# A change to a kernel

A Trainium2 kernel in Tile. Each change is traced through the code before it is run; then its result is given, and at the end why.

## The inputs

From the reference program:

~~~python
D_MODEL = 1024
BATCH = 1
SEQ = 512
DEPTH = 1
GMLP_WIDTH = 512
GMLP_GROUPS = 8
GMLP_HEAD = GMLP_WIDTH // GMLP_GROUPS
CHUNK = 128
S5_WIDTH = 256
S5_GROUP_CH = 16
S5_GROUPS = S5_WIDTH // S5_GROUP_CH
S5_STATE = 64
P_TOTAL = 2 * GMLP_WIDTH + S5_WIDTH + 2 * D_MODEL
N_EXPERTS = 16
CAPACITY_FACTOR = 2
EXPERT_FF = 2048
EPS = 1e-6
D_MIX = D_MODEL
D_LRU = D_MIX // 2
LRU_HEADS = 8
LRU_HEAD_DIM = D_LRU // LRU_HEADS
LRU_CONV = 4
LRU_C = 8.0
D_RET = D_MIX - D_LRU
RET_HEADS = 4
RET_HEAD_DIM = D_RET // RET_HEADS
RET_CHUNK = 128
ROPE_BASE = 10000.0
D_IN = 2 * D_LRU + 4 * D_RET
SPLITS = (D_LRU, 2 * D_LRU, 2 * D_LRU + D_RET, 2 * D_LRU + 2 * D_RET, 2 * D_LRU + 3 * D_RET)
D_FF = 3 * D_MODEL
FFN_CONV = 3
NORM_EPS = 1e-6
_drawn_inputs = setup_inputs
def setup_inputs(seed=0):
    out = dict(first_inputs(seed))
    for name, value in second_inputs(seed + 1).items():
        if name != "x":
            out[name + "_2"] = value
    return out
def setup_inputs(seed=0):
    import zlib
    import numpy as np
    out = dict(_drawn_inputs(seed))
    spreads = {}
    factors = {'b_gate': 5.367,
     'gmlp_ln_g': 4.205,
     'gmlp_ln_b': 3.741,
     's5_lam_re': 64.0,
     's5_b_re': 2.79,
     's5_b_im': 2.812,
     's5_c_im': 2.756,
     's5_b_glu': 8.0,
     'norm2_g': 2.862,
     'lru_gate_a_b_2': 29.639,
     'lru_gate_x_b_2': 8.0,
     'ret_norm_gain_2': 3.051,
     'ffn_conv_b_2': 4.537,
     'lru_norm_gain_2': 2.677}
    for name, (base, spread) in spreads.items():
        noise = np.random.default_rng([zlib.crc32(name.encode()), seed]).standard_normal(out[name].shape)
        drawn = base * np.exp(spread * noise) if base else spread * noise
        out[name] = __import__('jax').numpy.asarray(drawn.astype(out[name].dtype))
    for name, factor in factors.items():
        out[name] = (out[name] * factor).astype(out[name].dtype)
    return out
~~~

## The kernel

This version passes the check below. Parts that the changes do not touch are left out, as marked.

~~~python
import math
from contextlib import ExitStack
import numpy as np
import concourse.bass as bass
import concourse.tile as tile
from concourse import mybir
F32 = mybir.dt.float32
F32R = mybir.dt.float32r
I32 = mybir.dt.int32
AF = mybir.ActivationFunctionType
ALU = mybir.AluOpType
PSUM = bass.MemoryType.PSUM
P = 128
D = 1024
TOK = 512
NTT = TOK // P
KD = D // P
W2PI_INV = 1.0 / (2.0 * math.pi)
MAGIC = 12582912.0
def _split_const(v, bits, parts):
    out = []
    for _ in range(parts - 1):
# ... lines 23 to 25 left out
        out.append(h)
        v -= h
    out.append(float(np.float32(v)))
# ... lines 29 to 32 left out
class K:
# ... lines 34 to 42 left out
    def split(self, src, hi, lo, g=None):
        if g is None:
            self.nc.scalar.activation(hi, src, AF.Copy)
            self.nc.vector.tensor_tensor(lo, src, hi.bitcast(F32), op=ALU.subtract)
        else:
            self.nc.scalar.activation(hi, src, AF.Copy, scale=g)
            self.nc.vector.scalar_tensor_tensor(lo, src, g, hi.bitcast(F32), op0=ALU.mult, op1=ALU.subtract)
    def mm3(self, out, lh, ll, rh, rl, start, stop):
# ... lines 51 to 53 left out
        t.matmul(out, ll, rh, start=False, stop=stop)
    def cmul(self, eng, orr, oi, ar, ai, br, bi, t1, t2):
        eng.tensor_tensor(t1, ar, br, op=ALU.mult)
        eng.tensor_tensor(t2, ai, bi, op=ALU.mult)
        eng.tensor_tensor(orr, t1, t2, op=ALU.subtract)
        eng.tensor_tensor(t1, ar, bi, op=ALU.mult)
        eng.tensor_tensor(t2, ai, br, op=ALU.mult)
        eng.tensor_tensor(oi, t1, t2, op=ALU.add)
# ... lines 62 to 112 left out
    def s5_small(self, sp, tp, S):
# ... lines 114 to 117 left out
        sm = sp.tile([P, 14, 16], F32, name="s5sm")
# ... lines 119 to 126 left out
        sc = sp.tile([P, 2, 16], F32, name="s5sc")
# ... lines 128 to 146 left out
        tw = sp.tile([P, 2, 512], F32, name="s5tw")
        S["tw"] = tw
        tv = lambda q, m, c: tw[:, q, :m * c].rearrange("p (m c) -> p m c", m=m)
        pw = sp.tile([P, 2, 9, 16], F32, name="s5pw")
# ... lines 151 to 156 left out
        while m < 8:
# ... lines 158 to 162 left out
        self.s5_kc(sp, S, 0)
# ... lines 164 to 180 left out
        bb = sp.tile([P, 2, 16, 16], F32, name="s5bb")
        bf = lambda q: q[:, :, None].to_broadcast([P, 16, 16])
        self.cmul(v, bb[:, 0], bb[:, 1], bc[:, 0], bc[:, 1], bf(fr), bf(fi), tv(0, 16, 16), tv(1, 16, 16))
        bn = sp.tile([P, 16, 16], F32, name="s5bn")
# ... lines 185 to 187 left out
        w8 = sp.tile([P, 2, 16], F32, name="s5w8")
        w4 = sp.tile([P, 2, 16], F32, name="s5w4")
        self.cmul(v, w4[:, 0], w4[:, 1], c1, s1, c1, s1, t1, t2)
        self.cmul(v, w8[:, 0], w8[:, 1], w4[:, 0], w4[:, 1], w4[:, 0], w4[:, 1], t1, t2)
        self.cmul(v, w4[:, 0], w4[:, 1], w8[:, 0], w8[:, 1], w8[:, 0], w8[:, 1], t1, t2)
        renorm(w4[:, 0], w4[:, 1])
        R8 = sm[:, 12]
        v.tensor_tensor(R8, R1, R1, op=ALU.mult)
        v.tensor_tensor(R8, R8, R8, op=ALU.mult)
        v.tensor_tensor(R8, R8, R8, op=ALU.mult)
        S["w8"], S["R8"] = w4, R8
# ... lines 199 to 212 stand in the diff
            s = slice(8 * hf + 4 * d, 8 * hf + 4 * d + 4)
            st = 1 if d == 0 else -1
            gt1 = sp.tile([P, 4, 9, 16], F32, name="s5gt1")
            gt2 = sp.tile([P, 4, 9, 16], F32, name="s5gt2")
# ... lines 217 to 226 stand in the diff
        cb = lambda q: bb[:, q, s][:, :, None, :].to_broadcast([P, 4, 8, 16])
        self.cmul(eng, br[:, 0], br[:, 1], pb(0), pb(1), cb(0), cb(1), wt1, wt2)
        yield
        for q in range(2):
            pt = ps.tile([P, 4, P], F32, name="pt", tag="t")
            for j in range(4):
                nc.tensor.transpose(pt[:, j, :], br[:, q, j].rearrange("p t h -> p (t h)"), self.ident)
            nc.scalar.activation(S["bct"][:, hf, d, q], pt, AF.Copy)
        yield
    def s5_rot(self, S):
        v = self.nc.vector
        E, tw, dec = S["E"], S["tw"], S["dec"]
        v.tensor_copy(E[:, :, 0], S["w8"])
        tv = lambda q, m: tw[:, q, :m * 16].rearrange("p (m c) -> p m c", m=m)
        m = 1
        while m < 64:
            b = lambda q: E[:, q, m - 1:m].to_broadcast([P, m, 16])
            self.cmul(v, E[:, 0, m:2 * m], E[:, 1, m:2 * m],
                      E[:, 0, 0:m], E[:, 1, 0:m], b(0), b(1), tv(0, m), tv(1, m))
# ... lines 246 to 251 left out
    def s5_local(self, sp, ps, S, hf):
        nc = self.nc
        v = nc.vector
        gs = sp.tile([16, 2, 8, 8, 16], F32, name="s5gs", tag="gx")
        for d in range(2):
            pg = [ps.tile([P, 4, P], F32, name="pg%d" % q, tag="t") for q in range(2)]
            for j in range(4):
                a = 8 * hf + 4 * d + j
                for m, (bm, kk) in enumerate(((S["bb"][:, 0], S["kr"]), (S["bn"], S["ki"]))):
                    for g2 in range(2):
                        r = slice(g2 * 64, g2 * 64 + 64)
                        nc.tensor.matmul(pg[g2][0:16, j, :], bm[r, a, :], kk[r, a, d:d + 8, :],
                                         start=(m == 0), stop=(m == 1))
            for g2 in range(2):
                nc.scalar.activation(gs[:, d, g2::2].rearrange("p a t h -> p a (t h)"), pg[g2][0:16], AF.Copy)
            yield
        gc = slice(8 * hf, 8 * hf + 8)
        dsk = S["dsk"]
        eye = self.ident[0:16, None, 0:16].to_broadcast([16, 8, 16])
        v.tensor_tensor(dsk[:, gc], dsk[:, gc], eye, op=ALU.mult)
        v.tensor_tensor(gs[:, 0, :, 0, :], gs[:, 0, :, 0, :], gs[:, 1, :, 7, :], op=ALU.add)
        v.tensor_tensor(gs[:, 0, :, 0, :], gs[:, 0, :, 0, :], dsk[:, gc], op=ALU.add)
        for t in range(8):
            r = slice(16 * t, 16 * t + 16)
            nc.sync.dma_start(S["M"][r, gc, t:8, :], gs[:, 0, :, 0:8 - t, :])
            if t:
                nc.sync.dma_start(S["M"][r, gc, 0:t, :], gs[:, 1, :, 7 - t:7, :])
        yield
    def s5_run(self, sp, ps, S, s_c, yT, hf):
        nc = self.nc
        v = nc.vector
        U = sp.tile([P, 8, 64], F32, name="s5U", tag="br")
        pt = ps.tile([P, 8, 64], F32, name="pu", tag="t")
        for j in range(8):
            for th in range(2):
                nc.tensor.matmul(pt[th * 64:th * 64 + 64, j, :], s_c[:, 8 * hf + j].rearrange("c t h -> c (t h)"),
# ... lines 288 to 290 left out
        xr = sp.tile([P, 2, 2, 8, 64], F32, name="s5X", tag="gx")
        X, RT = xr[:, 0], xr[:, 1]
        T1, T2 = S["tw"][:, 0], S["tw"][:, 1]
        er = S["E"].rearrange("p q c a -> p q a c")
        r4 = lambda t: t.rearrange("p (a c) -> p a c", a=4)
        a1, a2, b1, b2 = r4(T1[:, :256]), r4(T1[:, 256:]), r4(T2[:, :256]), r4(T2[:, 256:])
        for d in range(2):
            V = []
            for q in range(2):
                pv = ps.tile([P, 4, 64], F32, name="pv", tag="t")
                for j in range(4):
                    for g2 in range(2):
                        r = slice(g2 * 64, g2 * 64 + 64)
                        nc.tensor.matmul(pv[r, j, :], S["bct"][:, hf, d, q, j, r], U[:, 2 * j + g2, :],
                                         start=True, stop=True)
                V.append(pv)
            yield
            s = slice(4 * d, 4 * d + 4)
            sa = slice(8 * hf + 4 * d, 8 * hf + 4 * d + 4)
            st = 1 if d == 0 else -1
            ec, es = er[:, 0, sa], er[:, 1, sa]
            v.tensor_tensor(a1, V[0][:, :, ::st], ec, op=ALU.mult)
            v.tensor_tensor(a2, V[1][:, :, ::st], es, op=ALU.mult)
            v.tensor_tensor(b1, V[1][:, :, ::st], ec, op=ALU.mult)
            v.tensor_tensor(b2, V[0][:, :, ::st], es, op=ALU.mult)
# ... lines 316 to 333 left out
        Y = sp.tile([P, 8, 4, 16], F32, name="s5Y", tag="s5gt1")
        pe = [ps.tile([P, 4, P], F32, name="py%d" % g2, tag="t") for g2 in range(2)]
        th_ = lambda t: t.rearrange("p t h -> p (t h)")
        for j in range(4):
            for g2 in range(2):
                r = slice(g2 * 64, g2 * 64 + 64)
                nc.tensor.matmul(pe[g2][r, j, :], U[:, 2 * j + g2, :], th_(S["M"][:, 8 * hf + 2 * j + g2]),
                                 start=True, stop=False)
            for n, (d, q) in enumerate(((0, 0), (0, 1), (1, 0), (1, 1))):
                a = 4 * d + j
                kk = S["kr"] if q == 0 else S["ki"]
                for g2 in range(2):
                    r = slice(g2 * 64, g2 * 64 + 64)
                    nc.tensor.matmul(pe[g2][r, j, :], RT[r, q, a, :], th_(kk[r, 8 * hf + a, 1 - d:9 - d, :]),
# ... lines 348 to 356 left out
        pr = slice(64 * hf, 64 * hf + 64)
        for hh in range(2):
            pt = ps.tile([P, 4, 2, 64], F32, name="pyt", tag="t")
            for j in range(4):
                nc.tensor.transpose(pt[0:64, j].rearrange("p a b -> p (a b)"),
                                    Y[:, 4 * hh + j].rearrange("p a h -> p (a h)"), self.ident)
            nc.scalar.activation(yv[pr, 4 * hh:4 * hh + 4], pt[0:64], AF.Gelu)
        yield
    def ring_tile(self, n=2048):
        p = self.rings[self.rn % len(self.rings)]
        self.rn += 1
        return p.tile([P, 2048], F32, name="wt%d" % self.rn, tag="w")[:, :n]
    def wload(self, src):
        a, b = [int(x) for x in src.shape[1:]]
# ... lines 371 to 379 stand in the diff
                sh = [int(x) for x in w.shape]
                m = int(np.prod(sh[1:]))
                hl = []
                for nm in ("wh", "wl"):
                    t = wp.tile([P, 512], F32R, name=nm, tag=nm, bufs=look + 1)[:, :m]
                    if len(sh) == 3:
                        t = t.rearrange("p (a b) -> p a b", a=sh[1])
                    hl.append(t)
                g = units[n][4] if len(units[n]) > 4 else None
                self.split(w, hl[0], hl[1], g)
                parts[n] = hl
        def start(n):
            if n < len(units) and units[n][0] is not None:
                units[n][0]()
        for n in range(load):
            start(n)
        for n in range(look):
            prep(n)
        for n, u in enumerate(units):
            start(n + load)
            prep(n + look)
            if u[2] is not None:
# ... lines 402 to 413 stand in the diff
    def block1(self):
        nc, i, tc = self.nc, self.i, self.tc
        v = nc.vector
        op = lambda st, name, bufs=1, **k: st.enter_context(tc.tile_pool(name=name, bufs=bufs, **k))
        stL, stR, stS, stM = ExitStack(), ExitStack(), ExitStack(), ExitStack()
        xp = self.xp
        wp = op(stL, "b1w")
        self.mp = op(stL, "b1m")
        tp = op(stL, "tmp", 2)
        psj = op(stL, "psj", 5, space=PSUM)
        pst = op(stL, "pst", 3, space=PSUM)
        ap = op(stR, "b1a", side="right")
        sp = op(stS, "s5", side="right")
        S = {}
# ... lines 428 to 437 stand in the diff
        S["bc"] = sp.tile([P, 4, 16, 16], F32, name="s5bc", tag="bc")
        nc.sync.dma_start(S["bc"], i["s5bc"].rearrange("p (a b c) -> p a b c", a=4, b=16))
        nc.sync.dma_start(self.ident, i["ident"])
        W = {}
        def ld(key, name, n, k):
            def f():
                W[key] = self.wload(i[name][n].rearrange("p (k n) -> p k n", k=k))
            return f
        ld("v0", "win", 1, 4)()
        x = xp.tile([P, NTT, D], F32, name="x0", tag="x")
        nc.sync.dma_start(x, i["x"].rearrange("(t p) d -> p t d", p=P))
        S["dsk"] = sp.tile([16, 16, 16], F32, name="s5dsk")
# ... lines 450 to 452 left out
        bs = ap.tile([P, 4, P], F32, name="bs")
        wgl = ap.tile([P, 2, 256], F32, name="wgl")
        self.s5_alloc(S)
        small = self.s5_small(sp, tp, S)
        next(small)
        xh = ap.tile([P, KD, TOK], F32R, name="xh")
        xl = ap.tile([P, KD, TOK], F32R, name="xl")
        pS = [(psj if j < 2 else pst).tile([P, 256], F32, name="ps%d" % j, tag="j" if j < 2 else "t") for j in range(4)]
# ... lines 461 to 467 stand in the diff
                for j in range(4):
                    self.mm3(pS[j], xh[:, k, j::4], xl[:, k, j::4], h, l, k == 0, k == KD - 1)
            def post():
                for j in range(4):
                    nc.scalar.activation(s_c[:, :, j, :], pS[j].rearrange("c (g h) -> c g h", g=16), AF.Copy)
            return (None, w, mm, post if k == KD - 1 else None)
        vu = xp.tile([P, 8, TOK], F32, name="vu", tag="x")
# ... lines 475 to 479 left out
        def v_unit(k):
            def mm(h, l):
                if k == 0:
                    pV.extend(psj.tile([P, 512], F32, name="pv%d" % t, tag="j") for t in range(NTT))
                for t in range(NTT):
                    ts = slice(t * P, (t + 1) * P)
                    self.mm3(pV[t], xh[:, k, ts], xl[:, k, ts], h, l, k == 0, k == KD - 1)
# ... lines 487 to 489 left out
            ldr = ld("v1", "win", 2, 4) if k == 4 else None
            return (ldr, lambda: W["v%d" % (k // 4)][:, k % 4], mm, post if k == KD - 1 else None)
        def cm_units(key, m, name, post, ldr=None, ps=None):
            box = []
            def unit(c):
                def mm(h, l):
                    if c == 0:
                        box.append(psj.tile([P, TOK], F32, name=name, tag="j"))
                    for k in range(4):
                        kk = 4 * c + k
                        self.mm3(box[0], h[:, k], l[:, k], xh[:, kk], xl[:, kk], kk == 0, kk == KD - 1)
                w = lambda: W[key][:, 4 * c:4 * c + 4, m * P:m * P + P]
                return (ldr if c == 0 else None, w, mm, (lambda: post(box[0])) if c else None)
            return [unit(0), unit(1)]
# ... lines 504 to 511 left out
        def bg_norm():
            for t in range(NTT):
                for hh in range(2):
                    junk = tp.tile([P, 512], F32, name="zz")
                    nc.scalar.activation(junk, x[:, t, hh * 512:hh * 512 + 512], AF.Square,
                                         accum_out=ss[:, t, hh:hh + 1])
# ... lines 518 to 520 left out
            self.rstd_v(tp, r1, s1, NTT, 1.0 / D, 1e-6, "r1")
            yield
            pb = pst.tile([P, TOK], F32, name="rb", tag="t")
# ... lines 524 to 550 left out
                v.tensor_scalar(s_c[:, :, j, :], s_c[:, :, j, :], rq[:, j:j + 1], None, op0=ALU.mult)
            yield
        yT = None
        def bg_early():
            yield from small
            tw = S["tw"]
            wt1 = tw[:, 0].rearrange("p (a t h) -> p a t h", a=4, t=8)
            wt2 = tw[:, 1].rearrange("p (a t h) -> p a t h", a=4, t=8)
# ... lines 559 to 578 stand in the diff
        units = [s_unit(k) for k in range(KD)] + [v_unit(k) for k in range(KD)]
        for m in range(4):
# ... lines 581 to 590 stand in the diff
            return f
        def g_units(m):
            out = []
            for ab in range(2):
                key = "g%d%d" % (m // 2, ab)
# ... lines 596 to 606 stand in the diff
                    nc.tensor.matmul(pz, wgl[:, k, m * P:(m + 1) * P], yT[:, k], start=(k == 0), stop=(k == 1))
                z = tp.tile([P, TOK], F32, name="zz")
                nc.scalar.activation(z, pz, AF.Sigmoid, bias=self.pc1[:, 24 + m:25 + m])
                yield
                v.tensor_tensor(z, z, yT[:, m], op=ALU.mult)
                self.split(z, bh[:, m], bl[:, m])
            for m in range(4):
                pz = pst.tile([P, NTT, P], F32, name="pz", tag="t")
                for n in range(NTT):
                    for g2 in range(2):
                        g = 2 * m + g2
                        nc.tensor.matmul(pz[g2 * 64:g2 * 64 + 64, n, :], vt[:, n, g * 64:g * 64 + 64], W["wsT"][:, g],
                                         start=True, stop=True)
                yield
                z = tp.tile([P, NTT, P], F32, name="zz")
                v.tensor_tensor(z, pz, bs[:, m][:, None, :].to_broadcast([P, NTT, P]), op=ALU.add)
# ... lines 623 to 649 stand in the diff
                    W["pup", ab] = pj
                def post(ab=ab):
# ... lines 652 to 666 stand in the diff
        self.route_tiles()
        xm = self.mp.tile([P, 6144], F32, name="xm", tag="m2")
        row16 = lambda q: xm[0:16, 4096 + 512 * q:4608 + 512 * q]
        wr = self.rp.tile([P, KD, 16], F32, name="wr")
        nc.gpsimd.dma_start(wr, i["wr"].rearrange("p (k e) -> p k e", k=KD))
        for k in range(KD):
            v.tensor_scalar(wr[:, k], wr[:, k], self.pc1[:, 32 + k:33 + k], None, op0=ALU.mult)
        r2 = self.r2
        ss = tp.tile([P, NTT, 2], F32, name="ss2")
        xT = [xm[:, D * t:D * t + D].rearrange("p (k t) -> p k t", k=KD) for t in range(NTT)]
# ... lines 677 to 682 left out
        def o_trans(nh, t):
            pt = pst.tile([P, 4, P], F32, name="pxt", tag="t")
# ... lines 685 to 687 left out
            nc.scalar.activation(xT[t][:, 4 * nh:4 * nh + 4], pt, AF.Copy)
        def o_unit(nh, tts, k, box):
            def mm(h, l):
                if k == 0:
                    for t in tts:
                        box[t] = psj.tile([P, 512], F32, name="po%d_%d" % (nh, t), tag="j")
                for t in tts:
                    ts = slice(t * P, (t + 1) * P)
                    self.mm3(box[t], mh[:, k, ts], ml[:, k, ts], h, l, k == 0, k == KD - 1)
# ... lines 697 to 699 left out
            ldr = ld("o%d%d" % (nh, k // 4), "wout", 2 * nh + k // 4, 4) if k % 4 == 0 and tts[0] == 0 else None
            return (ldr, lambda: W["o%d%d" % (nh, k // 4)][:, k % 4], mm, post if k == KD - 1 else None)
# ... lines 702 to 712 left out
        units = [o_unit(0, (0, 1, 2, 3), k, {}) if k == 0 else None for k in range(0)]
        b0, b1, b2 = {}, {}, {}
        units = [o_unit(0, (0, 1, 2, 3), k, b0) for k in range(KD)]
        units += [o_unit(1, (0, 1), k, b1) for k in range(KD)] + [o_unit(1, (2, 3), k, b2) for k in range(KD)]
        self.dense(units, wp, [bg_trans()])
# ... lines 718 to 721 left out
        self.rstd(tp, r2, sq, NTT, 1.0 / D, 1e-6, "r2")
        lg = pst.tile([P, NTT, 16], F32, name="plg", tag="t")
        for t in range(NTT):
            for k in range(KD):
                nc.tensor.matmul(lg[:, t], xT[t][:, k], wr[:, k], start=(k == 0), stop=(k == KD - 1))
# ... lines 727 to 739 left out
        pt = pst.tile([P, TOK], F32, name="psc", tag="t")
# ... lines 741 to 743 left out
        v.tensor_scalar(sd, sq, 1.0 / D, 1e-6, op0=ALU.mult, op1=ALU.add)
# ... lines 745 to 755 left out
        ps = pst.tile([P, NTT, 16], F32, name="psl", tag="t")
        for t in range(NTT):
            nc.tensor.transpose(ps[:, t], self.slotT[:, t * P:(t + 1) * P], self.ident[0:16, 0:16])
        v.tensor_copy(self.slot, ps)
        stL.close()
# ... lines 761 to 764 left out
        self.slot = p.tile([P, NTT, 16], F32, name="slot")
# ... lines 766 to 770 left out
    def moe(self, acc, pool, ps):
# ... lines 772 to 777 left out
        def scatter(e, y, oht):
            for t in range(NTT):
                pp = [ps.tile([P, 512], F32, name="psc%d_%d_%d" % (e, t, n), tag="s", bufs=2) for n in range(2)]
# ... lines 781 to 786 left out
        for e in range(16):
            if e % 2 == 0:
                oh = pool.tile([P, NTT, 2, 64], F32, name="oh%d" % e, tag="oh", bufs=2)
# ... lines 790 to 793 left out
                xs = pool.tile([P, KD, 2, 64], F32, name="xs%d" % e, tag="xs", bufs=2)
                for hh in range(2):
                    pt = ps.tile([P, 4, P], F32, name="pga%d_%d" % (e, hh), tag="t", bufs=1)
                    for k in range(4):
                        kk = 4 * hh + k
# ... lines 799 to 802 left out
                    g = self.pc1[:, 32 + 4 * hh:36 + 4 * hh][:, :, None].to_broadcast([P, 4, P])
                    v.tensor_tensor(xs[:, 4 * hh:4 * hh + 4].rearrange("p k q s -> p k (q s)"), pt, g, op=ALU.mult)
            pg = [ps.tile([P, 512], F32, name="pg%d_%d" % (e, j), tag="g%d" % j, bufs=1) for j in range(2)]
            pu = [ps.tile([P, 512], F32, name="pu%d_%d" % (e, j), tag="u%d" % j, bufs=1) for j in range(2)]
            for w, pp in ((i["w_gate"], pg), (i["w_up"], pu)):
                for k in range(KD):
                    wt = self.wload(w[e, k * P:(k + 1) * P, None, :])
                    for j in range(2):
                        for h in range(2):
                            c0 = 1024 * j + 512 * h
                            nc.tensor.matmul(pp[j][64 * h:64 * h + 64], xs[:, k, e % 2], wt[:, 0, c0:c0 + 512],
                                             start=(k == 0), stop=(k == KD - 1))
            pt = ps.tile([P, TOK], F32, name="pse%d" % e, tag="t", bufs=1)
            nc.tensor.matmul(pt, ident[0:16, e:e + 1].to_broadcast([16, P]), self.slotT, start=True, stop=True)
            oht = pool.tile([P, TOK], F32, name="oht%d" % e, tag="oht", bufs=2)
            v.tensor_scalar(oht, pt, iop, None, op0=ALU.is_equal)
            pt = ps.tile([P, 1], F32, name="pgt%d" % e, tag="t", bufs=1)
# ... lines 820 to 823 left out
            gt = pool.tile([P, 1], F32, name="gt%d" % e, tag="gt", bufs=2)
            v.tensor_copy(gt, pt)
            gT = pool.tile([P, 2, 4, P], F32, name="gT%d" % e, tag="gT", bufs=2)
            for j in range(2):
                sg = pool.tile([P, 512], F32, name="sg%d_%d" % (e, j), tag="sg", bufs=2)
                nc.scalar.activation(sg, pg[j], AF.Silu)
                v.tensor_tensor(sg, sg, pu[j], op=ALU.mult)
                pt = ps.tile([P, 4, P], F32, name="ptr%d_%d" % (e, j), tag="t", bufs=1)
# ... lines 832 to 834 left out
            pd = ps.tile([P, 512], F32, name="pd%d" % e, tag="t", bufs=1)
# ... lines 836 to 843 left out
            y = pool.tile([P, 512], F32, name="y%d" % e, tag="y", bufs=2)
            nc.scalar.activation(y, pd, AF.Copy, scale=gt)
# ... lines 846 to 869 left out
    def norm_T(self, src, tp, tw, ps, r, gcol, uh, ul):
        nc = self.nc
        for t in range(NTT):
            un = tw.tile([P, D], F32, name="un%d" % t, tag="un", bufs=1)
            nc.scalar.activation(un, src(t), AF.Copy, scale=r(t))
            ts = slice(t * P, t * P + P)
            for hh in range(2):
                pt = ps.tile([P, 4, P], F32, name="put%d_%d" % (t, hh), tag="t")
                for k in range(4):
                    nc.tensor.transpose(pt[:, k], un[:, (4 * hh + k) * P:(4 * hh + k + 1) * P], self.ident)
                g = self.pc2[:, gcol + 4 * hh:gcol + 4 * hh + 4][:, :, None].to_broadcast([P, 4, P])
                w = tp.tile([P, 4, P], F32, name="unw", tag="zz")
                nc.vector.tensor_tensor(w, pt, g, op=ALU.mult)
                ks = slice(4 * hh, 4 * hh + 4)
                self.split(w, uh[:, ks, ts], ul[:, ks, ts])
    def mixer2(self, acc, st):
        nc, i, tc = self.nc, self.i, self.tc
        v = nc.vector
        op = lambda name, bufs=1, **k: st.enter_context(tc.tile_pool(name=name, bufs=bufs, **k))
        ap = op("m2a")
        wp = op("m2w", 2)
        tp = op("m2t", 2)
        psj = op("m2j", 5, space=PSUM)
        pst = op("m2p", 3, space=PSUM)
        wtile = lambda nm, n: wp.tile([P, 1024], F32R, name=nm, tag=nm)[:, :n]
        fg = ap.tile([P, D], F32, name="fg", tag="bc")
# ... lines 896 to 898 left out
        h = self.xp.tile([P, NTT, D], F32, name="h", tag="x")
        uh = ap.tile([P, KD, TOK], F32R, name="uh", tag="uh")
        ul = ap.tile([P, KD, TOK], F32R, name="ul", tag="ul")
        for t in range(NTT):
            c = slice(t, t + 1)
            nc.scalar.activation(wtile("wh", D), acc[:, t], AF.Square, accum_out=ss[:, 0, c])
            v.tensor_tensor(acc[:, t], acc[:, t], fg, op=ALU.mult)
            nc.scalar.activation(wtile("wl", D), acc[:, t], AF.Square, accum_out=ss[:, 1, c])
            self.rstd(tp, r3[:, 0, c], ss[:, 0, c], 1, 1.0 / D, 1e-6, "r3a%d" % t)
            v.tensor_tensor(r3[:, 1, c], r3[:, 0, c], r3[:, 0, c], op=ALU.mult)
            v.tensor_tensor(r3[:, 1, c], r3[:, 1, c], ss[:, 1, c], op=ALU.mult)
            self.rstd(tp, r3[:, 2, c], r3[:, 1, c], 1, 1.0 / D, 1e-6, "r3b%d" % t)
            v.tensor_tensor(r3[:, 3, c], r3[:, 0, c], r3[:, 2, c], op=ALU.mult)
            v.tensor_scalar(h[:, t], acc[:, t], r3[:, 0, c], None, op0=ALU.mult)
        self.norm_T(lambda t: acc[:, t], tp, wp, pst, lambda t: r3[:, 3, t:t + 1], 0, uh, ul)
        self.dump("h0", h.rearrange("p a b -> p (a b)"))
        def cm_tile(w, sl, name):
            hh = wtile("wh", 1024).rearrange("p (k n) -> p k n", k=8)
            ll = wtile("wl", 1024).rearrange("p (k n) -> p k n", k=8)
            self.split(w[:, :, sl], hh, ll)
            pj = psj.tile([P, TOK], F32, name=name, tag="j")
            for k in range(KD):
                self.mm3(pj, hh[:, k], ll[:, k], uh[:, k], ul[:, k], k == 0, k == KD - 1)
# ... lines 922 to 927 left out
        for m in range(4):
# ... lines 929 to 937 left out
            pr = pst.tile([P, TOK], F32, name="plr%d" % m, tag="t")
            nc.tensor.matmul(pr, bd[:, 0, m], xc, start=True, stop=True)
            pi = pst.tile([P, TOK], F32, name="pli%d" % m, tag="t")
            nc.tensor.matmul(pi, bd[:, 1, m], xc, start=True, stop=True)
            T = tp.tile([P, TOK], F32, name="lT%d" % m, tag="lT")
# ... lines 943 to 958 left out
        sl = pst.tile([P, NTT], F32, name="psl2", tag="t")
        ysq = []
        for m in range(4):
# ... lines 962 to 967 left out
            q = tp.tile([P, TOK], F32, name="lsq%d" % m, tag="lsq", bufs=4)
            nc.scalar.activation(q, yl[:, m], AF.Square)
            ysq.append(q)
# ... lines 971 to 975 left out
        cr = ap.tile([P, D], F32, name="cr", tag="bc")
# ... lines 977 to 988 left out
        for n, nm in enumerate("qkvg"):
            wq = [self.wload(i["win2t"][2 * n + q].rearrange("p (k n) -> p k n", k=4)) for q in range(2)]
            pp = [psj.tile([P, 512], F32, name="p%s%d" % (nm, t), tag="j") for t in range(NTT)]
            for k in range(KD):
                hh, ll = wtile("wh", 512), wtile("wl", 512)
                self.split(wq[k // 4][:, k % 4], hh, ll)
                for t in range(NTT):
                    ts = slice(t * P, (t + 1) * P)
                    self.mm3(pp[t], uh[:, k, ts], ul[:, k, ts], hh, ll, k == 0, k == KD - 1)
            for t in range(NTT):
                ts = slice(t * P, (t + 1) * P)
                if nm in "qk":
# ... lines 1001 to 1015 left out
                    pt = pst.tile([P, 4, P], F32, name="pt%s%d" % (nm, t), tag="t")
# ... lines 1017 to 1026 left out
        S = None
        for t in range(NTT):
            ts = slice(t * P, (t + 1) * P)
            pS = pst.tile([P, 4, P], F32, name="pS%d" % t, tag="t")
# ... lines 1031 to 1040 left out
            if t < NTT - 1:
# ... lines 1042 to 1044 left out
                pK = pst.tile([P, 4, P], F32, name="pK%d" % t, tag="t")
                for hd in range(4):
                    nc.tensor.matmul(pK[:, hd], kr[:, t, hd * P:(hd + 1) * P], vz[:, hd], start=True, stop=True)
                Sn = tp.tile([P, 4, P], F32, name="S%d" % t, tag="lsq", bufs=4)
# ... lines 1049 to 1067 left out
        mh = ap.tile([P, KD, TOK], F32R, name="m2h", tag="uh")
        ml = ap.tile([P, KD, TOK], F32R, name="m2l", tag="ul")
        for m in range(4):
            g = pc[:, 48 + m:49 + m]
            nc.scalar.activation(mh[:, m], yl[:, m], AF.Copy, scale=g)
            v.scalar_tensor_tensor(ml[:, m], yl[:, m], g, mh[:, m].bitcast(F32), op0=ALU.mult, op1=ALU.subtract)
        for t in range(NTT):
            ts = slice(t * P, (t + 1) * P)
            pt = pst.tile([P, 4, P], F32, name="pyr%d" % t, tag="t")
            for hd in range(4):
                nc.tensor.transpose(pt[:, hd], yr[:, t, hd * P:(hd + 1) * P], self.ident)
            self.split(pt, mh[:, 4:8, ts], ml[:, 4:8, ts])
        for n in range(2):
            ns = slice(512 * n, 512 * n + 512)
            for half in range(2):
                wq = self.wload(i["wout2"][2 * half + n].rearrange("p (k n) -> p k n", k=4))
                pp = [psj.tile([P, 512], F32, name="pw%d%d%d" % (n, half, t), tag="j") for t in range(NTT)]
                for k in range(4):
                    hh, ll = wtile("wh", 512), wtile("wl", 512)
                    self.split(wq[:, k], hh, ll)
                    for t in range(NTT):
                        ts = slice(t * P, (t + 1) * P)
                        kk = 4 * half + k
                        self.mm3(pp[t], mh[:, kk, ts], ml[:, kk, ts], hh, ll, k == 0, k == 3)
# ... lines 1092 to 1099 left out
    def ffn2(self, h, st):
        nc, i, tc = self.nc, self.i, self.tc
        v = nc.vector
        op = lambda name, bufs=1, **k: st.enter_context(tc.tile_pool(name=name, bufs=bufs, **k))
        ap = op("f2a")
        wp = op("f2w", 3)
        tp = op("f2t", 2)
# ... lines 1107 to 1110 left out
        wtile = lambda nm, n: wp.tile([P, 1024], F32R, name=nm, tag=nm)[:, :n]
        og = ap.tile([P, D], F32, name="og")
        nc.gpsimd.dma_start(og, i["og"])
        uh = ap.tile([P, KD, TOK], F32R, name="u2h")
        ul = ap.tile([P, KD, TOK], F32R, name="u2l")
        ss = tp.tile([P, NTT], F32, name="ss5")
        r5 = tp.tile([P, NTT], F32, name="r5")
        for t in range(NTT):
            c = slice(t, t + 1)
            nc.scalar.activation(wtile("wh", D), h[:, t], AF.Square, accum_out=ss[:, c])
            self.rstd(tp, r5[:, c], ss[:, c], 1, 1.0 / D, 1e-6, "r5%d" % t)
        class JP:
            tile = staticmethod(lambda sh, dt, name, tag: psj.tile(sh, dt, name=name, tag="j"))
        self.norm_T(lambda t: h[:, t], tp, wp, JP, lambda t: r5[:, t:t + 1], 8, uh, ul)
        NG, FG = 4, 6
        for g in range(NG):
            gh = gp.tile([P, FG, TOK], F32R, name="gh%d" % g, tag="gh")
            gl = gp.tile([P, FG, TOK], F32R, name="gl%d" % g, tag="gl")
            for f in range(FG):
                ff = FG * g + f
                br = []
                W = self.wload(i["wffu"][ff].rearrange("p (k n) -> p k n", k=8))
                for b in range(2):
                    hh = wtile("wh", 1024).rearrange("p (k n) -> p k n", k=8)
                    ll = wtile("wl", 1024).rearrange("p (k n) -> p k n", k=8)
                    self.split(W[:, :, b * P:(b + 1) * P], hh, ll)
                    pj = psj.tile([P, TOK], F32, name="pf%d_%d" % (ff, b), tag="j")
                    for k in range(KD):
                        self.mm3(pj, hh[:, k], ll[:, k], uh[:, k], ul[:, k], k == 0, k == KD - 1)
                    c = 24 * b + ff
                    cw = lambda j: pc[:, 52 + 48 * j + c:53 + 48 * j + c]
                    xc = tp.tile([P, TOK], F32, name="fc%d_%d" % (ff, b), tag="fc%d" % b)
# ... lines 1143 to 1146 left out
                    br.append(xc)
                nc.scalar.activation(br[0], br[0], AF.Gelu_apprx_tanh)
                v.tensor_tensor(br[0], br[0], br[1], op=ALU.mult)
                self.split(br[0], gh[:, f], gl[:, f])
            for n in range(2):
                ns = slice(512 * n, 512 * n + 512)
                pp = [psd.tile([P, 512], F32, name="pdn%d_%d_%d" % (g, n, t), tag="d") for t in range(NTT)]
                for f in range(FG):
                    if f % 3 == 0:
                        W = self.wload(i["wffd"][g * 4 + 2 * n + f // 3].rearrange("p (k n) -> p k n", k=3))
                    hh, ll = wtile("wh", 512), wtile("wl", 512)
                    self.split(W[:, f % 3], hh, ll)
                    for t in range(NTT):
                        ts = slice(t * P, (t + 1) * P)
                        self.mm3(pp[t], gh[:, f, ts], gl[:, f, ts], hh, ll, f == 0, f == FG - 1)
# ... lines 1162 to 1165 left out
        for t in range(NTT):
            c = slice(t, t + 1)
            nc.scalar.activation(wtile("wh", D), h[:, t], AF.Square, accum_out=ss[:, c])
            self.rstd(tp, r6[:, c], ss[:, c], 1, 1.0 / D, 1e-6, "r6%d" % t)
            v.scalar_tensor_tensor(h[:, t], h[:, t], r6[:, c], og, op0=ALU.mult, op1=ALU.mult)
            nc.sync.dma_start(self.out[t * P:(t + 1) * P], h[:, t])
    def run(self):
        tc = self.tc
        st = ExitStack()
# ... lines 1175 to 1181 stand in the diff
        with tc.manual_schedule():
# ... lines 1183 to 1189 stand in the diff
                mo = op(s3, "moe")
                ps = op(s3, "psm", 1, space=PSUM)
                self.moe(acc, mo, ps)
                self.dump("x1", acc.rearrange("p a b -> p (a b)"))
        self.rings = [ring1]
        self.post_consts(op(st, "pcp"))
        with ExitStack() as s4:
            h = self.mixer2(acc, s4)
        with ExitStack() as s5:
            self.ffn2(h, s5)
        st.close()
def layout(inp):
# ... lines 1202 to 1207 left out
    o["xT"] = c(x.T)
# ... lines 1209 to 1214 left out
    o["win"] = c(np.stack([flat(b) for b in blocks]))
    perm = np.arange(256).reshape(8, 2, 16).transpose(1, 0, 2).reshape(256)
    o["wglu"] = flat(kp(a["s5_w_glu"][0][perm][:, perm]))
    bg = a["s5_b_glu"][0][perm].reshape(2, P).T
# ... lines 1219 to 1223 left out
    o["pc1"] = c(np.concatenate([col(a["norm1_g"][0]), col(a["b_gate"][0]), bg, np.zeros((P, 6), np.float32),
# ... lines 1225 to 1229 left out
    def st(m):
# ... lines 1231 to 1233 left out
    ld = np.broadcast_to(a["s5_log_dt"][0][:, :, None], (2, 16, 64))
    o["s5par"] = c(np.concatenate([st(a["s5_lam_re"][0]), st(a["s5_lam_im"][0]), st(ld)], 1))
    o["s5bc"] = flat(np.stack([st(a["s5_b_re"][0]), st(a["s5_b_im"][0]),
                               st(a["s5_c_re"][0].transpose(0, 1, 3, 2)), st(a["s5_c_im"][0].transpose(0, 1, 3, 2))], 1))
# ... lines 1238 to 1249 left out
    for q, nm in enumerate(("lru_gate_a_w_2", "lru_gate_x_w_2")):
# ... lines 1251 to 1282 left out
def kernel(**inputs):
    import concourse.bacc as bacc
    from concourse.bass_utils import run_bass_kernel_spmd
# ... lines 1286 to 1291 left out
    out = nc.dram_tensor("out_0", (TOK, D), F32, kind="ExternalOutput").ap()
# ... lines 1293 to 1295 left out
    return r.results[0]["out_0"].reshape(1, TOK, D)
~~~

## The check

Each version is built for the chip and then run in the instruction-level simulator with its race detector on. The run must end, and the outputs must be finite and agree with the reference within bounds. A version can fail by a data race, a semaphore race, a deadlock, NaN or inf, wrong values, a read of memory that it has not written, or a refusal by the build. The simulator fills memory that was never written with NaN and refuses most reads of bytes that still belong to an earlier tile. Tile gives a tile its slot at its first write; tiles of one tag take their slots in the order in which the code first writes them, while other ready work may be reordered; a deadlock over slots is found when the kernel is built. The race detector takes semaphore waits and drains, with what follows from them, as order. Queue order serves between TensorE's matmuls and transposes, except in the row-tile case below; on another engine it does not order a compute instruction's write after an earlier compute instruction's read, whatever the distance. It also counts as data races, when nothing orders them, two engines on one PSUM bank and 32-partition quadrant, reads included; two matmuls from different row tiles of one tiling mode into one bank and quadrant; and two Pool instructions in which different Q7 cores both read or both write the same 16 partitions, the cores being counted from each operand's start partition. A wait on an engine's compute instruction covers its earlier compute instructions. Most reads of SBUF or PSUM bytes last written under another tensor's name are refused, padding included.

## Change 1, to the kernel above

~~~diff
--- before.py
+++ after.py
@@ -199,14 +199,15 @@
         yield
     def s5_alloc(self, S):
         m0 = self.mp.tile([P, 4096], F32, name="s5m0", tag="m0")
-        m1 = self.mp.tile([P, 4096], F32, name="s5m1", tag="m1")
         m2 = self.mp.tile([P, 6144], F32, name="s5m2", tag="m2")
         S["bct"] = m0.rearrange("p (f d q a s) -> p f d q a s", f=2, d=2, q=2, a=4)
-        S["E"] = m1[:, 0:2048].rearrange("p (q c a) -> p q c a", q=2, c=64)
-        S["M"] = m1[:, 2048:4096].rearrange("p (g t h) -> p g t h", g=16, t=8)
         S["kr"] = m2[:, 0:2304].rearrange("p (a k h) -> p a k h", a=16, k=9)
         S["ki"] = m2[:, 2304:4608].rearrange("p (a k h) -> p a k h", a=16, k=9)
         S["dec"] = m2[:, 4608:5632].rearrange("p (a c) -> p a c", a=16)
+    def s5_alloc1(self, S):
+        m1 = self.mp.tile([P, 4096], F32, name="s5m1", tag="m1")
+        S["E"] = m1[:, 0:2048].rearrange("p (q c a) -> p q c a", q=2, c=64)
+        S["M"] = m1[:, 2048:4096].rearrange("p (g t h) -> p g t h", g=16, t=8)
     def s5_kc(self, sp, S, hf):
         g = self.nc.gpsimd
         for d in range(2):
@@ -217,10 +218,10 @@
             pb = lambda q: S["pw"][:, q, ::st, s].rearrange("p k a -> p a k")[:, :, :, None].to_broadcast([P, 4, 9, 16])
             cb = lambda q: S["bc"][:, 2 + q, s][:, :, None, :].to_broadcast([P, 4, 9, 16])
             self.cmul(g, S["kr"][:, s], S["ki"][:, s], pb(0), pb(1), cb(0), cb(1), gt1, gt2)
-    def s5_bc(self, sp, ps, S, hf, d, eng, wt1, wt2):
+    def s5_bc(self, sp, ps, S, hf, d, eng, wt1, wt2, tag="br"):
         nc = self.nc
         s = slice(8 * hf + 4 * d, 8 * hf + 4 * d + 4)
-        br = sp.tile([P, 2, 4, 8, 16], F32, name="s5br", tag="br", bufs=1)
+        br = sp.tile([P, 2, 4, 8, 16], F32, name="s5br", tag=tag, bufs=1)
         pw, bb = S["pw"], S["bb"]
         pk = (lambda q: pw[:, q, 7::-1, s]) if d == 0 else (lambda q: pw[:, q, 0:8, s])
         pb = lambda q: pk(q).rearrange("p k a -> p a k")[:, :, :, None].to_broadcast([P, 4, 8, 16])
@@ -371,9 +372,11 @@
         t = self.ring_tile(a * b).rearrange("p (a b) -> p a b", a=a)
         self.nc.sync.dma_start(t, src)
         return t
-    def dense(self, units, wp, bg=(), look=3, load=8):
+    def dense(self, units, wp, bg=(), look=3, load=6, rate=1.0):
         parts = {}
         bg = list(bg)
+        credit = 0.0
+        self.bgdone = []
         def prep(n):
             if n < len(units) and units[n][1] is not None:
                 w = units[n][1]()
@@ -402,12 +405,15 @@
                 u[2](*parts.pop(n, (None, None)))
             if u[3] is not None:
                 u[3]()
-            while bg:
+            credit += rate
+            while bg and credit >= 1.0:
                 try:
                     next(bg[0])
-                    break
+                    credit -= 1.0
                 except StopIteration:
                     bg.pop(0)
+                    self.bgdone.append(n)
+        print("bg left", len(bg), self.bgdone)
         for g in bg:
             for _ in g:
                 pass
@@ -428,10 +434,10 @@
         S["par"] = sp.tile([P, 48], F32, name="s5par")
         nc.sync.dma_start(S["par"], i["s5par"])
         nc.sync.dma_start(self.pc1, i["pc1"])
-        xT = [self.ring_tile().rearrange("p (k t) -> p k t", k=4) for q in range(2)]
+        xT = self.mp.tile([P, 4096], F32, name="xT", tag="m1").rearrange("p (q k t) -> p q k t", q=2, k=4)
         ws = self.ring_tile().rearrange("p (k n) -> p k n", k=8)
         for q in range(4):
-            nc.sync.dma_start(xT[q // 2][:, 2 * (q % 2):2 * (q % 2) + 2],
+            nc.sync.dma_start(xT[:, q // 2, 2 * (q % 2):2 * (q % 2) + 2],
                               i["xT"][256 * q:256 * q + 256].rearrange("(k p) t -> p k t", p=P))
             nc.sync.dma_start(ws[:, 2 * q:2 * q + 2],
                               i["win"][0][:, 512 * q:512 * q + 512].rearrange("p (k n) -> p k n", k=2))
@@ -461,7 +467,7 @@
         s_c = sp.tile([P, 16, 4, 16], F32, name="s_c")
         def s_unit(k):
             def w():
-                xk = xT[k // 4][:, k % 4]
+                xk = xT[:, k // 4, k % 4]
                 self.split(xk, xh[:, k], xl[:, k], self.pc1[:, k:k + 1])
                 return ws[:, k]
             def mm(h, l):
@@ -559,20 +565,21 @@
             yield from bg_norm()
             self.s5_kc(sp, S, 1)
             yield from self.s5_bc(sp, pst, S, 0, 0, v, wt1, wt2)
+            gt = [sp.tile([P, 4, 8, 16], F32, name="s5gw%d" % q, tag="s5gt%d" % (q + 1)) for q in range(2)]
+            b10 = self.s5_bc(sp, pst, S, 1, 0, nc.gpsimd, *gt, tag="br2")
+            next(b10)
             yield from self.s5_bc(sp, pst, S, 0, 1, v, wt1, wt2)
+            self.s5_alloc1(S)
             yield from self.s5_local(sp, pst, S, 0)
+            yield from b10
+            b11 = self.s5_bc(sp, pst, S, 1, 1, nc.gpsimd, *gt, tag="br2")
+            next(b11)
             yield from self.s5_rot(S)
+            yield from self.s5_local(sp, pst, S, 1)
+            yield from b11
         def bg_mid():
             nonlocal yT
             yield from bg_ln()
-            gt = [sp.tile([P, 4, 8, 16], F32, name="s5gw%d" % q, tag="s5gt%d" % (q + 1)) for q in range(2)]
-            b10 = self.s5_bc(sp, pst, S, 1, 0, nc.gpsimd, *gt)
-            next(b10)
-            yield from self.s5_local(sp, pst, S, 1)
-            yield from b10
-            b11 = self.s5_bc(sp, pst, S, 1, 1, nc.gpsimd, *gt)
-            next(b11)
-            yield from b11
             yT = sp.tile([P, 2, TOK], F32, name="s5yT", tag="bc")
             yield from self.s5_run(sp, pst, S, s_c, yT, 0)
             yield from self.s5_run(sp, pst, S, s_c, yT, 1)
@@ -581,10 +588,9 @@
             units += cm_units("u%d" % (m // 2), m % 2, "pu%d" % m, u_post(m),
                               ld("u%d" % (m // 2), "win", 3 + m // 2, 8) if m % 2 == 0 else None)
         gts = {}
-        gpool = [tp]
         def g_post(m, ab):
             def f(pj):
-                gt = gpool[0].tile([P, TOK], F32, name="gt%d_%d" % (m, ab), tag="gt", bufs=2 if gpool[0] is tp else 6)
+                gt = tp.tile([P, TOK], F32, name="gt%d_%d" % (m, ab), tag="gt", bufs=6)
                 v.tensor_tensor(gt, pj, rb, op=ALU.mult)
                 nc.scalar.activation(gt, gt, AF.Sigmoid, bias=self.pc1[:, 8 + 8 * ab + m:9 + 8 * ab + m])
                 gts[m, ab] = gt
@@ -596,11 +602,10 @@
                 out += cm_units(key, m % 2, "pg%d_%d" % (m, ab), g_post(m, ab),
                                 ld(key, "win", 5 + 2 * (m // 2) + ab, 8) if m % 2 == 0 else None)
             return out
-        units += g_units(0)
-        self.dense(units, wp, [bg_early(), bg_mid()])
-        ab_ = self.mp.tile([P, 12, TOK], F32R, name="abhl", tag="m2")
-        ah, al, bh, bl = ab_[:, 0:4], ab_[:, 4:8], ab_[:, 8:10], ab_[:, 10:12]
+        B = {}
         def bg_branch():
+            ab_ = self.mp.tile([P, 12, TOK], F32R, name="abhl", tag="m2")
+            ah, al, bh, bl = ab_[:, 0:4], ab_[:, 4:8], ab_[:, 8:10], ab_[:, 10:12]
             for m in range(2):
                 pz = pst.tile([P, TOK], F32, name="pgl", tag="t")
                 for k in range(2):
@@ -623,27 +628,20 @@
                 zf = z.rearrange("p a b -> p (a b)")
                 v.tensor_tensor(zf, zf, ut[:, m], op=ALU.mult)
                 self.split(zf, ah[:, m], al[:, m])
+            B["a"], B["b"] = (ah, al), (bh, bl)
+            B["x"] = xp.tile([P, NTT, D], F32, name="x1", tag="x")
+            nc.gpsimd.dma_start(B["x"], i["x"].rearrange("(t p) d -> p t d", p=P))
+            B["mh"] = self.mp.tile([P, KD, TOK], F32R, name="mh", tag="m0")
+            B["ml"] = self.mp.tile([P, KD, TOK], F32R, name="ml", tag="m1")
             yield
-        br = bg_branch()
-        next(br)
-        next(br)
-        next(br)
-        stS.close()
-        mid = op(stM, "mid", side="right")
-        gpool[0] = mid
-        self.dense(g_units(1), wp, [br])
-        x = xp.tile([P, NTT, D], F32, name="x1", tag="x")
-        self.x = x
-        nc.gpsimd.dma_start(x, i["x"].rearrange("(t p) d -> p t d", p=P))
-        mh = self.mp.tile([P, KD, TOK], F32R, name="mh", tag="m0")
-        ml = self.mp.tile([P, KD, TOK], F32R, name="ml", tag="m1")
         def up_units(m):
             ms = slice((m % 2) * P, (m % 2) * P + P)
             out = []
-            for ab, (nk, hh, ll) in enumerate(((4, ah, al), (2, bh, bl))):
+            for ab, nk in enumerate((4, 2)):
                 def w(ab=ab):
                     return W["ab%d" % (m // 2)][:, 0:4, ms] if ab == 0 else W["ab%d" % (m // 2)][:, 4:6, ms]
-                def mm(h, l, nk=nk, hh=hh, ll=ll, ab=ab):
+                def mm(h, l, nk=nk, ab=ab):
+                    hh, ll = B["ab"[ab]]
                     pj = psj.tile([P, TOK], F32, name="pup%d_%d" % (m, ab), tag="j")
                     for k in range(nk):
                         self.mm3(pj, h[:, k], l[:, k], hh[:, k], ll[:, k], k == 0, k == nk - 1)
@@ -652,15 +650,19 @@
                     v.tensor_tensor(gts[m, ab], gts[m, ab], W["pup", ab], op=ALU.mult)
                     if ab:
                         v.tensor_tensor(gts[m, 0], gts[m, 0], gts[m, 1], op=ALU.add)
-                        self.split(gts[m, 0], mh[:, m], ml[:, m])
+                        self.split(gts[m, 0], B["mh"][:, m], B["ml"][:, m])
                 ldr = ld("ab%d" % (m // 2), "wup", m // 2, 6) if ab == 0 and m % 2 == 0 else None
                 out.append((ldr, w, mm, post))
             return out
-        units = up_units(0) + up_units(1)
-        for m in range(2, 8, 2):
-            units += g_units(m) + g_units(m + 1) + up_units(m) + up_units(m + 1)
-        self.dense(units, wp)
-        stM.close()
+        units += g_units(0) + g_units(1) + g_units(2)
+        for m in range(8):
+            units += up_units(m)
+            if m + 3 < 8:
+                units += g_units(m + 3)
+        self.dense(units, wp, [bg_early(), bg_mid(), bg_branch()], rate=1.8)
+        self.x = x = B["x"]
+        mh, ml = B["mh"], B["ml"]
+        stS.close()
         stR.close()
         self.rp = op(self.stR2, "rp", side="right")
         self.ring2 = op(self.stR2, "ring2", 9, side="right")
@@ -1175,7 +1177,7 @@
         op = lambda s, name, bufs=1, **k: s.enter_context(tc.tile_pool(name=name, bufs=bufs, **k))
         self.cp = op(st, "cp")
         self.xp = op(st, "xp")
-        ring1 = op(st, "ring1", 3)
+        ring1 = op(st, "ring1", 2)
         self.rings, self.rn = [ring1], 0
         self.consts()
         self.stR2 = ExitStack()
@@ -1183,7 +1185,7 @@
             self.block1()
         with self.stR2 as s2:
             ring3 = op(s2, "ring3", 3, side="right")
-            self.rings, self.rn = [ring1] * 3 + [self.ring2] * 9 + [ring3] * 3, 0
+            self.rings, self.rn = [ring1] * 2 + [self.ring2] * 9 + [ring3] * 3, 0
             self.accp = op(st, "accp")
             acc = self.accp.tile([P, NTT, D], F32, name="acc", tag="acc")
             with ExitStack() as s3:
~~~

### Trace

1. The hunks in order.
 - `s5_alloc` / `s5_alloc1`: tile `s5m1` (tag `m1`, 4096 F32), holding `E` and `M`, is created later.
 - `s5_bc`: gains a `tag` argument. `br2` is a second 4 KiB buffer (2·4·8·16 F32).
 - `dense`: `load` falls from 8 to 6, and `rate` credits drive the background generators.
 - `xT`: moves from two ring tiles to one `mp` tile, tag `m1`; `s_unit` indexes it as `xT[:, k // 4, k % 4]`.
 - `bg_early` / `bg_mid`: the half-1 `s5_bc` and `s5_local` move forward, and `b10`/`b11` run on Pool with tag `br2`.
 - `g_post`: `gt` is always in `tp`, `bufs=6`.
 - `bg_branch`: now allocates `abhl` (tag `m2`), `x1` (tag `x`), `mh` (`m0`) and `ml` (`m1`), passed on through `B`.
 - Units: one list and one `dense` call, with `g_units` three ahead of `up_units`.
 - `run`: `ring1` falls from 3 to 2 slots, and the later `rings` list matches.

2. The `m1` chain. Is `s5m1` written while `xT` is still read? Tag `m1` has one slot (`op(stL, "b1m")`, bufs 1). The readers of `xT` are the splits in `s_unit.w`, k = 0..7. These run in `prep`, so with look 3 the one for k = 7 is emitted while unit 4 runs. `E` and `M` are first written in `s5_rot` and `s5_local`, both after `s5_alloc1`, and Tile makes that write wait for the release of `xT`. `xT` itself is filled by four DMAs over q = 0..3, each covering two k blocks of 512, so all 4096 columns are written. That closes it.

3. Pool operands of `b10`/`b11`. `cmul` on `nc.gpsimd` reads `pw`, `bb` and `gt` and writes `gt` and `br`, all of them SBUF tiles from `sp`. The PSUM part is a TensorE transpose and a ScalarE copy, so Pool never touches PSUM, which the Trainium skill forbids it. The tags `s5gt1`/`s5gt2` are reused after `s5_kc(sp, S, 1)`; the later `s5Y` on tag `s5gt1` comes after `yield from b11`. Legal.

4. Space. `tp` gains four `gt` buffers of 2 KiB (+8 KiB), `sp` gains `br2` (+4 KiB), and `ring1` loses one 8 KiB slot. The net is +4 KiB while `s5` is open; the `mid` pool disappears. The total cannot be formed, because many lines are left out.

5. `B` before use. `up_units` reads `B["ab"[ab]]` inside `mm`, at emission. The first such unit has index 8 + 8 + 8 + 12 = 36, so about 36·1.8 ≈ 64 background steps have been granted by then. The printed yields are well below that, but several generators are partly left out, so the exact count cannot be formed.

6. The ring. Every `wload` in `block1` takes a tile of tag `w` from `ring1`, which now has 2 slots. The order of first writes is `ws`, `v0`, `v1`, `u0`, `u1`, then from `g_units` `g00`, `g01` (m = 0) and `g10`, `g11` (m = 2), then `ab0` from `up_units(0)`, then `g20`, `g21`, `ab1` and so on. The loader line is `ld(key, ...) if m % 2 == 0 else None`, so m = 2 loads `g10` and `g11`, and m = 3 reuses them, since `key = "g%d%d" % (m // 2, ab)` gives `g10`, `g11` for both.

7. First trips. `ws` takes slot 0 and `v0` slot 1. `v1` needs `ws` released, by the splits of `s_unit` 0..7, which come before the v splits. `u0` needs `v0` released, by `v_unit` 0..3, and `u1` needs `v1` released, all earlier in the code. `g00` needs `u0`, used by u units m = 0, 1, before `g_units(0)`; `g01` needs `u1`, also earlier. These loads may be issued six units early, and then they only wait for splits of earlier units. No cycle here.

8. Middle trip. Units 24 to 35 are `g_units(0)`, `g_units(1)`, `g_units(2)`; unit 36 begins `up_units(0)`, and then the loop appends `g_units(3)` as units 38 to 41. `g10` replaces `g00`, whose last readers are in `g_units(1)`, before `g_units(2)`; `g11` replaces `g01` likewise. After that both slots hold `g10` and `g11`, and both are still to be read by `g_units(3)`.

9. Does `ab0` then have a slot? Its load waits for `g10` or `g11` to be released. `g10` is last read by the splits of units 38 and 39, `g11` by those of 40 and 41. The splits of units 36 and 37 read `W["ab0"]` and come earlier in the code. With 3 slots `ab0` would have had one of its own; with 2 it has none.

10. Can a reorder free it? The splits of 36 and of 38 both write `wh` tiles: `t = wp.tile([P, 512], F32R, name=nm, tag=nm, bufs=look + 1)`. Tiles of one tag are first written in code order, so the `wh` of unit 36 is written before that of unit 38. Unit 36's split needs the `ab0` load; that load needs the splits of 38 and 39 (or 40 and 41). On ScalarE the splits also stand in one queue, which the Trainium skill calls strict FIFO. The circle is: load `ab0` → release of `g10`/`g11` → splits of `g_units(3)` → `wh` order after the split of unit 36 → load `ab0`. Prefetch depth 6 changes only when the load is issued, and neither it nor look 3 changes the circle.

11. Remaining places, briefly. `x1` on tag `x` follows `vu`, whose reads in `bg_branch` precede it. `mh` on `m0` follows `bct`, and `ml` on `m1` follows `E`/`M`, both read last in `s5_run`. No fault shows there.

12. Weighing. The slot circle at `ab0` rests on printed lines only and holds on every schedule that keeps the tag order. The space sum and the background count are merely unproven. The forecast is that the build should find a deadlock over the two `ring1` slots before anything is simulated.

Verdict before the run: it deadlocks (chance of passing: 4 in 100).

### Result

The version deadlocked.

~~~text
DeadlockException: Deadlock detected!
Tile wt10_1512 (needed by I-1513, InstDMACopy from kernel.py::373) is waiting for a slot of tag 'w' of pool 'ring1' (bufs=2); all of that tag's slots are held by wt8_1338, wt9_1436.
If the tiles on a line above must be live at the same time, raise bufs= for their tag or give some of them another tag.
  line 1295, in kernel: with tile.TileContext(nc) as tc:
~~~

## Trying a fix

Steps 8 to 10 found it: wt10 is `ab0`, and the holders wt8 and wt9 are `g10` and `g11`, in `ring1` with bufs=2. A repair can use a unit order that reads both gate tiles out before `up_units`; a third slot would cost 8 KiB.

~~~diff
--- before.py
+++ after.py
@@ -591,5 +591,5 @@
         def g_post(m, ab):
             def f(pj):
-                gt = tp.tile([P, TOK], F32, name="gt%d_%d" % (m, ab), tag="gt", bufs=6)
+                gt = tp.tile([P, TOK], F32, name="gt%d_%d" % (m, ab), tag="gt", bufs=4)
                 v.tensor_tensor(gt, pj, rb, op=ALU.mult)
                 nc.scalar.activation(gt, gt, AF.Sigmoid, bias=self.pc1[:, 8 + 8 * ab + m:9 + 8 * ab + m])
@@ -642,4 +642,6 @@
                     return W["ab%d" % (m // 2)][:, 0:4, ms] if ab == 0 else W["ab%d" % (m // 2)][:, 4:6, ms]
                 def mm(h, l, nk=nk, ab=ab):
+                    while "a" not in B:
+                        next(bgs)
                     hh, ll = B["ab"[ab]]
                     pj = psj.tile([P, TOK], F32, name="pup%d_%d" % (m, ab), tag="j")
@@ -655,10 +657,12 @@
                 out.append((ldr, w, mm, post))
             return out
-        units += g_units(0) + g_units(1) + g_units(2)
-        for m in range(8):
-            units += up_units(m)
-            if m + 3 < 8:
-                units += g_units(m + 3)
-        self.dense(units, wp, [bg_early(), bg_mid(), bg_branch()], rate=1.8)
+        for m in range(0, 8, 2):
+            units += g_units(m) + g_units(m + 1) + up_units(m) + up_units(m + 1)
+        def bg_all():
+            yield from bg_early()
+            yield from bg_mid()
+            yield from bg_branch()
+        bgs = bg_all()
+        self.dense(units, wp, [bgs], rate=1.8)
         self.x = x = B["x"]
         mh, ml = B["mh"], B["ml"]
~~~

Each `ab` tile now follows both gate tiles' last splits, so two slots serve. Four `gt` tiles are live per pair; with bufs=4 the change adds 4 + 4 − 8 = 0 KiB while `s5` is open. The first up unit moves from 36 to 32, about 57 background steps, perhaps too few; the `while` loop emits the rest before `B` is read. Left-out yields and a fault hidden behind the deadlock remain the risk; passing is somewhat likelier than not. Chance of passing: 66 in 100.

The patched version passed the check.

The run confirms that the reordered units place every load in two slots; the patched version was not run on a chip. It cures the fault and gives up the three-ahead lead: `g_units(m)` and `g_units(m + 1)` now stand directly ahead of `up_units(m)` and `up_units(m + 1)`. The smaller `gt` ring and the `while` loop were not tested alone, so neither is shown to be needed, and the run does not show how many background steps the loop emits.

## Why change 1 failed

The deciding rule is stated in the check: tiles of one tag are first written in code order. Unit 36's `wh` and `wl` tiles therefore come before those of units 38 to 41, the readers that would have to free a slot for unit 36's own weights. Before the change, `g_units(m) + g_units(m + 1)` stood ahead of `up_units(m)`, with three slots in `ring1`.

On a chip. The build stops while the instructions are being ordered, so no program exists and nothing reaches a chip.

The trace in hindsight. The forecast of the trace was right, and steps 8 to 10 decided it. Step 10's remark on the ScalarE queue is not needed; the `wh` tag order carries the circle.

Step 5's background count and step 4's space total rest on left-out lines, and step 11's claim of last reads partly does too. The patched version keeps `rate=1.8` and the tag reuse of step 11, which the check accepts there. It does not settle steps 4 and 5 for the failing version, because it lowers `gt` to `bufs=4`, starts the up units at 32 and makes sure that `B` is filled by a loop.

To carry over. When a ring loses slots or the unit order is changed, list for each load the tiles still to be read by later units. If they fill all the slots, and each of them has a reader that takes a tile of a shared tag after the reader of the new load takes its own, the load cannot be placed.
